# A change to a kernel

A Trainium2 kernel in raw Bass. Each change is traced through the code before it is run; then its result is given, and at the end why.

## The inputs

From the reference program:

~~~python
D_MODEL = 1024
BATCH = 1
SEQ = 256
DEPTH = 4
N_MIXERS = 3
N_A_LAYERS = (DEPTH + 2) // 3
N_B_LAYERS = (DEPTH + 1) // 3
N_C_LAYERS = DEPTH // 3
RMS_EPS = 1e-6
A_EXPAND = 128
A_HEADS = D_MODEL // A_EXPAND
A_HEAD_V = D_MODEL // A_HEADS
A_CHUNK = 64
B_HEAD_DIM = 128
B_HEADS = D_MODEL // B_HEAD_DIM
B_BLOCK = 256
B_TOPK = 3
B_QUERY_BLOCK = 128
REL_BUCKETS = 32
REL_MAX_DISTANCE = 1024
C_WINDOWS = (2, 4, 8, 16)
C_GROUPS = len(C_WINDOWS)
C_GROUP_DIM = D_MODEL // C_GROUPS
D_FF = 4 * D_MODEL
kernel_name = "hybrid_hgrn2_moba_pool_decoder"
_drawn_inputs = setup_inputs
def setup_inputs(seed: int = 0) -> dict:
    key = jax.random.key(seed)
    ks = jax.random.split(key, 16)
    def nrm(k, shape, fan_in):
        return jax.random.normal(k, shape, jnp.float32) * (fan_in ** -0.5)
    def gain(k, shape, s=0.05):
        return 1.0 + s * jax.random.normal(k, shape, jnp.float32)
    return {
        'x': jax.random.normal(ks[0], (BATCH, SEQ, D_MODEL), jnp.float32),
        'norm_mix': gain(ks[1], (DEPTH, D_MODEL)),
        'norm_mlp': gain(ks[2], (DEPTH, D_MODEL)),
        'norm_final': gain(ks[3], (D_MODEL,)),
        'a_w_in': nrm(ks[4], (N_A_LAYERS, D_MODEL, 4 * D_MODEL), D_MODEL),
        'a_lower_bound': jax.random.normal(ks[5], (N_A_LAYERS, A_HEADS * A_EXPAND), jnp.float32),
        'a_head_norm': gain(ks[6], (N_A_LAYERS, A_HEAD_V)),
        'a_w_out': nrm(ks[7], (N_A_LAYERS, D_MODEL, D_MODEL), D_MODEL),
        'b_w_qkv': nrm(ks[8], (N_B_LAYERS, D_MODEL, 3 * D_MODEL), D_MODEL),
        'b_w_out': nrm(ks[9], (N_B_LAYERS, D_MODEL, D_MODEL), D_MODEL),
        'rel_bias': 0.3 * jax.random.normal(ks[10], (REL_BUCKETS, B_HEADS), jnp.float32),
        'c_w_group': nrm(ks[11], (N_C_LAYERS, C_GROUPS, C_GROUP_DIM, C_GROUP_DIM), C_GROUP_DIM),
        'c_scale': gain(ks[12], (N_C_LAYERS, D_MODEL), 0.1),
        'mlp_w1': nrm(ks[13], (DEPTH, D_MODEL, D_FF), D_MODEL),
        'mlp_w2': nrm(ks[14], (DEPTH, D_FF, D_MODEL), D_FF),
    }
def setup_inputs(seed=0):
    import zlib
    import numpy as np
    out = dict(_drawn_inputs(seed))
    spreads = {}
    factors = {'a_lower_bound': 3.053}
    for name, (base, spread) in spreads.items():
        noise = np.random.default_rng([zlib.crc32(name.encode()), seed]).standard_normal(out[name].shape)
        drawn = base * np.exp(spread * noise) if base else spread * noise
        out[name] = __import__('jax').numpy.asarray(drawn.astype(out[name].dtype))
    for name, factor in factors.items():
        out[name] = (out[name] * factor).astype(out[name].dtype)
    return out
~~~

## The kernel

This version passes the check below. Parts that the changes do not touch are left out, as marked.

~~~python
from contextlib import ExitStack
import numpy as np
import concourse.bass as bass
from concourse import mybir
P = 128
ALU = mybir.AluOpType
ACT = mybir.ActivationFunctionType
AX = mybir.AxisListType
F32 = mybir.dt.float32
F32R = mybir.dt.float32r
U8 = mybir.dt.uint8
SEQ, D, DFF, DEPTH, HEADS, BUCKETS = 256, 1024, 4096, 4, 8, 32
KT = D // P
TT = SEQ // P
CH = 512
# ... lines 16 to 22 left out
SATURATED = 40.0
# ... lines 24 to 52 left out
class Chain:
    def __init__(self, eng, sem):
        self.eng, self.own, self.counts, self.last = eng, sem, {}, None
    def did(self, ins, sem=None, value=None):
        key = "own" if sem is None else sem.name
        self.counts[key] = self.counts.get(key, 0) + 1 if value is None else value
        ins.then_inc(self.own if sem is None else sem, 1)
        self.last = (self.own if sem is None else sem, self.counts[key])
    def settle(self, back=0):
        if self.last:
            self.eng.wait_ge(self.last[0], self.last[1] - back)
def build_decoder(nc, x, norm_mix, norm_mlp, norm_final, a_w_in, a_lower_bound, a_head_norm, a_w_out,
# ... lines 65 to 71 left out
        first_group[name] = len(groups)
        groups.extend(sources)
# ... lines 74 to 80 stand in the diff
            phase(f"in{layer}", [cols(b_w_qkv[0], n) for n in (0, 2, 1, 3, 4, 5)])
            phase(f"out{layer}", [cols(b_w_out[0], n) for n in range(2)])
# ... lines 83 to 88 left out
    for layer in range(DEPTH):
# ... lines 90 to 96 left out
    with ctx:
        def sb(name, shape, dt=F32):
            return ctx.enter_context(nc.sbuf_tensor(name, shape, dt))
        def sem(name):
            return ctx.enter_context(nc.semaphore(name))
# ... lines 102 to 108 left out
        arena = sb("arena", [P, 12800])
        arena_r = sb("arena_r", [P, 4096], F32R)
        rstd = sb("rstd", [P, SEQ])
        ident = sb("ident", [P, P])
        ones = sb("ones", [P, P])
        gains = sb("gains", [P, 90])
# ... lines 115 to 118 left out
        small = sb("small", [P, 16])
        eps_col = sb("eps_col", [P, 1])
        rcol = sb("rcol", [P, TT])
# ... lines 122 to 129 left out
        oh = arena_r[:, 0:2048].rearrange("p (a b) -> p a b", a=HEADS)
        ol = arena_r[:, 2048:4096].rearrange("p (a b) -> p a b", a=HEADS)
# ... lines 132 to 142 left out
        scratch = [(carve(6144 + 1024 * s, 512), carve(6656 + 1024 * s, 512)) for s in range(2)]
        hn_flat = hn[:, :, :].rearrange("p a b -> p (a b)")
        ff = hn_flat.rearrange("p (q t h x) -> p q t h x", q=2, t=TT, h=4)
        tree_flat = tree[:, :, :].rearrange("p q n -> p (q n)")
        att = carve(10240, 4, 3, P)
        cmb = carve(11776, 4, P)
        pick = [pick0[:, :], carve(12288, 512)]
        gz = [carve(at, 512) for at in (0, 512, 2048, 2560)]
        def halves(flat, at, m, swap, count=4 * P):
# ... lines 152 to 181 left out
        yh, yl = (w.rearrange("p (t a) b -> p t (a b)", t=TT) for w in (oh, ol))
        x_tok = carve(0, TT, D)
        y_tok = carve(0, 4, CH)
        x_plain = carve(4096, KT, SEQ)
        final_gain = carve(6144, D)
# ... lines 187 to 193 stand in the diff
        misc_pair = ctx.enter_context(nc.psum_tensor("misc", [P, 2, 512], F32))
        misc = [misc_pair[:, i, :] for i in range(2)]
        bias_dram = nc.dram_tensor("bias_rows", [HEADS, 4 * SEQ], F32, kind="Internal").ap()
        raw_in = [[sem(f"raw_in{p}{u}") for u in range(2)] for p in range(2)]
        hi_done, lo_done, down_done = sem("hi_done"), sem("lo_done"), sem("down_done")
        bank_ready, bank_free = sem("bank_ready"), sem("bank_free")
# ... lines 200 to 217 left out
        silu_z, sig_done = sem("silu_z"), sem("sig_done")
        f_z, fk_done, f_ready, tree_ready = sem("f_z"), sem("fk_done"), sem("f_ready"), sem("tree_ready")
# ... lines 220 to 228 stand in the diff
                                                 sem("p_mm"), sem("p_sb"))
        silu_done = sem("silu_done")
# ... lines 231 to 249 left out
        def free_count(layer):
            return {0: 0, 1: 14, 3: 26}[layer]
        def used(g):
            for layer in range(DEPTH):
                for name in ("in", "out", "mlp"):
# ... lines 255 to 260 left out
                    elif name != "mlp":
                        found = bank_ready, b + 2 * k + 2, 0
# ... lines 263 to 266 left out
                    else:
                        found = bank_ready, b + 2 * (k if k < 2 else (k + 1) // 2) + 2, 4
            return found
# ... lines 270 to 276 stand in the diff
            return x_plain if n == 2 * DEPTH - 1 else xT
# ... lines 278 to 285 stand in the diff
                eng.wait_ge(cross_sb, 2 * j + quad + 1)
            else:
                eng.wait_ge(g_read, 14 * j + 7 * quad + at + 1)
        @block.sync
        def _(sp):
            for half in range(2):
                cs = slice(half * CH, (half + 1) * CH)
# ... lines 293 to 366 left out
        def _(pe):
# ... lines 368 to 565 left out
            def first_group_products(g, need):
# ... lines 567 to 591 left out
                for half in range(2):
# ... lines 593 to 600 left out
                    for i in range(2):
                        mm = low(half, i)
                        if half:
                            mm.then_inc(bank_ready, 1)
                    if half == 0:
                        mm.then_inc(unit_free, 1)
            def outputs(weights, p):
# ... lines 608 to 614 left out
                mm.then_inc(o_mm, 1)
            for layer in range(DEPTH):
                n = mix_norm(layer)
                g0, b0 = first_group[f"in{layer}"], first_bank[f"in{layer}"]
                need = lambda kt, n=n: need_x(n, kt)
                j = layer // 3
                if layer % 3 == 0:
# ... lines 622 to 637 left out
                    def level_product(level):
                        if level >= 2:
                            wait_level_taken(pe, j, level - 2)
                        elif level == 0 and layer == 0:
                            pe.wait_ge(gains_sb, 2)
                        gb = acc[2 + level % 2]
                        pe.wait_ge(p_done[level // 8], 8 * j + level % 8 + 1)
                        quad, lev = divmod(level, 8)
                        if lev == 7:
                            pe.wait_ge(k_done, 14 * j + 7 * quad + 7)
                        else:
                            pe.wait_ge(k_sb, 14 * j + 7 * quad + lev + 1)
                        for h in range(4):
                            at = 1024 * quad + h * P
                            if lev == 7:
                                pk, pq = kq[:, quad, 0, h, :], qf[:, quad, 1, h, :]
                            else:
                                pk = pick[lev % 2][:, h * P:(h + 1) * P]
                                pq = halves(flat_qf, at, LEVELS[lev], True, P)
                            mm = pe.matmul(gb[:, h * P:(h + 1) * P], pk, pq, start=True, stop=True)
                        mm.then_inc(g_mm, 1)
                    def diagonal_products(quad):
                        pe.wait_ge(fk_done, 4 * j + 2 * (quad + 1))
                        pe.wait_ge(silu_done, 8 * j + 2 * (quad + 1))
                        for tile in range(TT):
                            gb = acc[tile] if quad else misc[tile]
                            for h in range(4):
                                mm = pe.matmul(gb[:, h * P:(h + 1) * P], kq[:, quad, tile, h, :], qq[:, quad, tile, h, :],
                                               start=True, stop=True)
# ... lines 667 to 701 stand in the diff
                        for q in range(2):
                            f = 2 * k + q
                            mm = t_block(go + f // 4, out_banks[k], q, f % 4, need_out, 4 * half, 4 * half + 4, (oh, ol))
                        return mm
                    asked = set()
                    def need_out(kt):
                        if kt // 2 not in asked:
                            asked.add(kt // 2)
                            pe.wait_ge(ol_done, o_count(layer) + kt // 2 + 1)
                    out_half(0, 0)
# ... lines 712 to 717 stand in the diff
                elif layer % 3 == 1:
                    pe.wait_ge(tab_in, 32)
                    pe.wait_ge(pool_const, 4)
                    pe.wait_ge(y_sb, 4 * (layer - 1) + 3)
                    pe.matmul(acc[2][0:HEADS, :], tab[:, :], bucket, start=True, stop=True).then_inc(bias_row_mm, 1)
                    def s_step(h):
                        s = acc[h % 2]
                        pe.wait_ge(bank_free, free_count(layer) + 4 * (h // 4 + 1))
# ... lines 726 to 728 left out
                        mm = pe.matmul(s[:, P:3 * P], qT[:, h, P:SEQ], kT[:, h, :], start=True, stop=True,
                                       skip_group_check=True)
# ... lines 731 to 747 left out
                    def bank_wait(k):
                        if k < 2:
                            pe.wait_ge(y_sb, 4 * (layer - 1) + k + 1)
                        elif k >= 4:
                            pe.wait_ge(bank_free, free_count(layer) + k - 1)
# ... lines 753 to 757 left out
                    pe.wait_ge(bank_free, free_count(layer) + 12)
# ... lines 759 to 761 left out
                if layer % 3 == 1:
                    go, bo = first_group[f"out{layer}"], first_bank[f"out{layer}"]
                    need_o = lambda kt, layer=layer: pe.wait_ge(ol_done, o_count(layer) + kt // 2 + 1)
# ... lines 765 to 772 left out
                elif layer % 3 == 2:
                    for c in range(2):
                        for t in range(TT):
# ... lines 776 to 791 left out
                            mm.then_inc(bank_ready, 1)
                            if (c, t) in ((0, 1), (1, 0)):
                                square_columns(n, c)
                    for k in range(4):
                        def band(i, t, y, w):
                            f, at = 2 * k + i, 1024 + k % 2 * 512 + t * SEQ
                            return pe.matmul(pool_banks[k][:, i * SEQ:(i + 1) * SEQ], y[:, t, f * P:(f + 1) * P],
                                             w[:, g0 % 2, k // 2, at:at + SEQ],
                                             start=i == 0 and t == 0 and y is yh and w is whi, stop=t == 1 and y is yl,
                                             skip_group_check=True)
# ... lines 802 to 829 left out
        def _(act):
# ... lines 831 to 833 left out
            def split_unit(g, u, it=None, n=2048, free=None):
                loads = 16 * (g // 2 + 1)
                act.wait_ge(raw_in[g % 2][u], loads if it is None else 32 * it + loads)
                if free is not None:
                    act.wait_ge(unit_free, free)
                elif g >= 2:
                    signal, at, step = used(g - 2)
                    act.wait_ge(signal, at if it is None else step * it + at)
                act.activation(whi[:, g % 2, u, 0:n], raw[:, g % 2, u, 0:n], ACT.Copy).then_inc(hi_done, 1)
# ... lines 843 to 845 left out
            def take_x(n, between={}):
                src = x_of(n)
                for f in range(KT):
# ... lines 849 to 855 left out
                    if f % 4 == 3:
                        fs = slice(f - 3, f + 1)
                        act.activation(hn[:, fs, :], src[:, fs, :], ACT.Square).then_inc(sq_ready, 1)
            def rms(n):
# ... lines 860 to 864 left out
                act.activation(rstd[:, :], rstd[:, :], ACT.Exp, scale=-0.5).then_inc(rstd_ready, 1)
# ... lines 866 to 871 left out
            def second_unit():
                act.wait_ge(raw_in[0][1], 16)
                for half, done in ((0, block_hi), (1, hi_done)):
                    at = slice(half * 1024, half * 1024 + 1024)
                    act.activation(whi[:, 0, 1, at], raw[:, 0, 1, at], ACT.Copy).then_inc(done, 1)
# ... lines 877 to 880 left out
            def turn(ins):
                ins.then_inc(gate_act, 1)
# ... lines 883 to 886 left out
            for layer in range(DEPTH):
                n = mix_norm(layer)
                g0, b0 = first_group[f"in{layer}"], first_bank[f"in{layer}"]
# ... lines 890 to 892 left out
                if layer == 2:
# ... lines 894 to 897 left out
                    for half, done in ((0, half_hi), (1, hi_done)):
                        part = slice(1024 * half, 1024 * half + 1024)
                        act.activation(whi[:, gm % 2, 0, part], raw[:, gm % 2, 0, part], ACT.Copy).then_inc(done, 1)
# ... lines 901 to 911 left out
                if layer % 3 == 0:
# ... lines 913 to 917 left out
                    def sigmoids(b):
                        act.wait_ge(f_z, 4 * j + b + 1)
                        z = scratch[b % 2][0].rearrange("p (t x) -> p t x", t=TT)
                        own = [(bank_of(ff, b), -1.0), (bank_of(kq, b), 1.0)]
                        for to, sign in own:
                            ch.did(act.activation(to.rearrange("p t h x -> p t (h x)"), z, ACT.Exp, scale=sign))
                        for to, _ in own:
                            flat = to.rearrange("p t h x -> p t (h x)")
                            ch.settle(1)
                            ch.did(act.activation(flat, flat, ACT.Ln, bias=1.0))
                        for last, (to, _) in enumerate(own):
                            ch.settle(1 - last)
                            if layer == 0:
                                flat = to.rearrange("p t h x -> p t (h x)")
                                ins = act.activation(flat, flat, ACT.Exp, scale=-1.0)
                            else:
                                for h in range(2):
                                    ins = act.activation(to[:, :, h, :], to[:, :, h, :], ACT.Exp, scale=-1.0,
# ... lines 936 to 942 stand in the diff
                        if i < 4:
                            z = bank_of(qq, i).rearrange("p t h x -> p t (h x)")
                            ch.did(act.activation(to.rearrange("p (t x) -> p t x", t=TT), z, ACT.Exp, scale=-1.0))
                        else:
                            ch.did(act.activation(to, gz[i - 4], ACT.Exp, scale=-1.0))
                        ch.settle()
                        ch.did(act.activation(to, to, ACT.Ln, bias=1.0))
                        ch.settle()
                        act.activation(to, to, ACT.Exp, scale=-1.0).then_inc(sig_done, 1)
                    def first_level(quad):
                        act.wait_ge(g_mm, 16 * j + 8 * quad + 1)
                        if quad:
                            act.wait_ge(part_done, 2 * j + 1)
                        act.activation(cmb, acc[2][:, :].rearrange("p (h x) -> p h x", h=4), ACT.Copy).then_inc(g_read, 1)
# ... lines 957 to 963 stand in the diff
                        act.wait_ge(g_mm, 16 * j + 8 * quad + 8)
                        act.wait_ge(att_zero, j + 1)
                        if quad:
# ... lines 967 to 987 stand in the diff
                            act.wait_ge(fk_done, 4 * j + 2 * quad + 2)
                            if quad:
                                act.wait_ge(g_mm, 16 * j + 7)
                        else:
                            act.wait_ge(k_done, 14 * j + 7 * quad + lev)
                            if lev >= 2:
                                act.wait_ge(g_mm, 16 * j + level - 1)
                            elif quad:
                                act.wait_ge(g_mm, 16 * j + 6)
                        m = LEVELS[lev]
                        act.activation(pick[lev % 2].rearrange("p (a s x) -> p a s x", s=2, x=m),
                                       halves(flat_k, 1024 * quad, m, False), ACT.Copy).then_inc(k_sb, 1)
                    out0 = first_group[f"out{layer}"]
                    split_unit(g0 + 2, 0, free=j + 1)
                    sigmoids(0)
                    split_unit(g0 + 2, 1)
                    sigmoids(1)
                    silu(0)
# ... lines 1006 to 1050 stand in the diff
                elif layer % 3 == 1:
                    def softmax(h):
                        act.wait_ge(smax, h + 1)
                        for t, cs in ((0, slice(0, P)), (1, slice(P, 3 * P))):
                            k = 2 * (h % 2) + t
                            ins = act.activation(probs[:, h % 2, cs], probs[:, h % 2, cs], ACT.Exp,
                                                 bias=small[:, 4 + k:5 + k], accum_out=small[:, 8 + k:9 + k])
                            ins.then_inc(sexp, 1)
                    def pt_copy(h):
                        act.wait_ge(p_mm, h + 1)
                        act.activation(pT[:, h, :], acc[2 + h % 2][:, 0:3 * P], ACT.Copy).then_inc(p_sb, 1)
# ... lines 1062 to 1069 left out
                    for p in range(4):
                        act.wait_ge(o_mm, o_count(layer) + p + 1)
                        act.activation(oh[:, 2 * p:2 * p + 2, :],
                                       o_banks[p][:, :].rearrange("p (a b) -> p a b", a=2), ACT.Copy)\
                            .then_inc(oh_done, 1)
                    split(g0 + 7)
                else:
                    for c in range(2):
                        for t in range(TT):
                            act.wait_ge(bank_ready, b0 + 2 * c + t + 1)
                            act.activation(yh[:, t, c * CH:(c + 1) * CH], acc[2 * c + t][:, :], ACT.Copy,
                                           scale=rcol[:, t:t + 1]).then_inc(yh_done, 1)
# ... lines 1082 to 1086 left out
                def hidden(par, b_at, r_at, down_at=None, first=False):
                    for i in range(2):
                        act.wait_ge(bank_ready, b_at + (i + 1))
                        if not first:
                            act.wait_ge(hh_done, r_at + (i - 1))
                        act.activation(act_u[:, i, :].rearrange("p (a b) -> p a b", a=2), up_pairs[i][:, :, SEQ:2 * SEQ],
                                       ACT.Copy).then_inc(low_sb, 1)
# ... lines 1094 to 1159 left out
        def _(dve):
            ch = Chain(dve, dve_chain)
            def split_unit(g, u, it=None, n=2048):
                at = 2 * g + u + 1
                dve.wait_ge(hi_done, at if it is None else 8 * it + at)
                dve.tensor_tensor(wlo[:, g % 2, u, 0:n], raw[:, g % 2, u, 0:n],
                                  whi[:, g % 2, u, 0:n].bitcast(F32), ALU.subtract).then_inc(lo_done, 1)
# ... lines 1167 to 1241 left out
            for layer in range(DEPTH):
                n = mix_norm(layer)
                g0, b0 = first_group[f"in{layer}"], first_bank[f"in{layer}"]
# ... lines 1245 to 1251 left out
                if layer == 2:
                    gm = g0 + 1
                    for half, done, count in ((0, half_hi, 1), (1, hi_done, 2 * gm + 1)):
                        part = slice(1024 * half, 1024 * half + 1024)
                        dve.wait_ge(done, count)
                        ins = dve.tensor_tensor(wlo[:, gm % 2, 0, part], raw[:, gm % 2, 0, part],
                                                whi[:, gm % 2, 0, part].bitcast(F32), ALU.subtract)
                    ins.then_inc(lo_done, 1)
                if layer % 3 == 0:
# ... lines 1261 to 1272 left out
                    def f_evict(b):
                        k = (0, 1, 4, 5)[b]
                        dve.wait_ge(bank_ready, b0 + k + 1)
# ... lines 1276 to 1286 left out
                    def f_c(b):
                        if layer == 3:
                            dve.wait_ge(fk_done, 4 * j + b + 1)
                            for h in range(2):
                                f = bank_of(ff, b)[:, h, :, :]
                                ins = dve.tensor_scalar(f, f, bounds[:, 3, 2 * b + h:2 * b + h + 1], None, ALU.add)
                            ch.did(ins, f_ready)
                    def q_evict(b):
                        k = (2, 3, 6, 7)[b]
                        dve.wait_ge(bank_ready, b0 + k + 1)
                        ch.did(scaled(bank_of(qq, b), hb[k % 2][:, :]), bank_free, free_count(layer) + k - 1)
                        ch.settle()
                        z = tokens_of(qq, b)
                        ch.did(dve.tensor_scalar(z, z, -SATURATED, None, ALU.max), silu_z)
                    def q_silu(b):
                        dve.wait_ge(sig_done, 8 * j + b + 1)
# ... lines 1303 to 1325 stand in the diff
                        own = slice(1024 * quad, 1024 * quad + 1024)
                        ch.did(dve.tensor_tensor(flat_qf[:, own], flat_q[:, own], hn_flat[:, own], ALU.mult), p_done[quad])
                    def operands(level):
                        quad, lev = divmod(level, 8)
                        at, m = 1024 * quad, LEVELS[lev - 1]
                        dve.wait_ge(g_mm, 16 * j + level)
# ... lines 1332 to 1334 left out
                        if lev == 7:
                            q = whole_tile(flat_qf, at + 512)
                            ch.did(dve.tensor_tensor(q, q, tile_totals(quad, 1), ALU.mult), p_done[quad])
# ... lines 1338 to 1340 left out
                    def key_operands(level):
                        quad, lev = divmod(level, 8)
                        at, m = 1024 * quad, LEVELS[lev - 1]
                        dve.wait_ge(k_sb, 14 * j + 7 * quad + lev)
                        if lev == 1:
                            dve.wait_ge(diag_mm, 4 * j + 2 * quad + 2)
                            dve.wait_ge(tree_ready, 2 * j + quad + 1)
                        ch.settle()
                        if lev == 7:
                            k = whole_tile(flat_k, at)
                            ch.did(dve.tensor_tensor(k, k, tile_totals(quad, 0), ALU.mult), k_done)
                        else:
                            k = halves(flat_k, at, m, False)
                            ch.did(dve.tensor_tensor(k, k, other_totals(quad, m, False), ALU.mult), k_done)
                    def over_heads(mask):
                        return mask.rearrange("p (h x) -> p h x", h=1).to_broadcast([P, 4, P])
                    def select(level):
                        dve.wait_ge(g_mm, 16 * j + level + 1)
                        gb = acc[2 + level % 2][:, :].rearrange("p (h x) -> p h x", h=4)
                        if level % 8 == 1:
                            dve.wait_ge(g_read, 14 * j + 7 * (level // 8) + 1)
                        ch.settle()
                        ch.did(dve.copy_predicated(cmb, over_heads(masks[:, level % 8, :]), gb), g_read)
                    def diagonals(quad):
                        if quad:
                            dve.wait_ge(o_mm, o_count(layer) + 2)
                        else:
                            dve.wait_ge(att_zero, j + 1)
                        for tile in range(TT):
                            dve.wait_ge(diag_mm, 4 * j + 2 * quad + tile + 1)
                            own = (acc if quad else misc)[tile][:, :].rearrange("p (h x) -> p h x", h=4)
                            ch.did(dve.copy_predicated(att[:, :, 2 * tile, :], over_heads(masks[:, 7, :]), own), diag_read)
                    def part_tiles(quad):
                        ch.settle()
                        ch.did(dve.copy_predicated(att[:, :, 0, :], over_heads(masks[:, 8, :]), cmb))
# ... lines 1376 to 1393 stand in the diff
                    f_evict(1)
                    f_bound(1)
                    split_unit(g0 + 2, 0)
                    column(n)
                    if layer == 0:
                        dve.wait_ge(gains_T, 2)
                        ch.did(dve.tensor_copy(gains[:, 32:90], acc[2][:, 32:90]), gains_sb)
                    q_evict(0)
                    split_unit(g0 + 2, 1)
# ... lines 1403 to 1459 stand in the diff
                    split_unit(out0 + 1, 1)
                elif layer % 3 == 1:
                    def row_max(h):
# ... lines 1463 to 1469 left out
                        ch.did(dve.tensor_tensor(probs[:, h % 2, 0:P], acc[h % 2][:, 0:P], bias_back[:, h, ::-1], ALU.add))
# ... lines 1471 to 1491 left out
                    def empty(k):
                        dve.wait_ge(bank_ready, b0 + k + 1)
# ... lines 1494 to 1497 left out
                        if c >= 4:
                            ins = dve.tensor_scalar(v[:, i, (c - 4) * CH:(c - 3) * CH], hb[i][:, :],
                                                    rcol[:, i:i + 1], None, ALU.mult)
                        elif c % 2 == 0:
                            ins = dve.scalar_tensor_tensor(out=qT[:, h:h + 2, :], in0=z, scalar=float(P) ** -0.5,
                                                           in1=r, op0=ALU.mult, op1=ALU.mult)
                        else:
                            ins = dve.tensor_tensor(kT[:, h:h + 2, :], z, r, ALU.mult)
# ... lines 1506 to 1517 left out
                    for p in range(4):
                        dve.wait_ge(oh_done, o_count(layer) + p + 1)
# ... lines 1520 to 1532 left out
                def mixed(k):
# ... lines 1534 to 1538 left out
                    if layer % 3 == 2:
                        for i in range(2):
                            f = 2 * k + i
                            ins = dve.scalar_tensor_tensor(out=xT[:, f, :], in0=pool_banks[k][:, i * SEQ:(i + 1) * SEQ],
# ... lines 1543 to 1545 left out
                    else:
                        ob = out_banks[k][:, :].rearrange("p (a b) -> p a b", a=2)
                        if layer == DEPTH - 1:
                            own = slice(SEQ - 1, P - 1, -1)
# ... lines 1550 to 1710 left out
~~~

## The check

Each version is built for the chip and then run in the instruction-level simulator with its race detector on. The run must end, and the outputs must be finite and agree with the reference within bounds. A version can fail by a data race, a semaphore race, a deadlock, NaN or inf, wrong values, a read of memory that it has not written, or a refusal by the build. The simulator fills memory that was never written with NaN and refuses most reads of bytes that still belong to an earlier tile. The race detector takes semaphore waits and drains, with what follows from them, as order. Queue order serves between TensorE's matmuls and transposes, except in the row-tile case below; on another engine it does not order a compute instruction's write after an earlier compute instruction's read, whatever the distance. It also counts as data races, when nothing orders them, two engines on one PSUM bank and 32-partition quadrant, reads included; two matmuls from different row tiles of one tiling mode into one bank and quadrant; and two Pool instructions in which different Q7 cores both read or both write the same 16 partitions, the cores being counted from each operand's start partition. A wait on an engine's compute instruction covers its earlier compute instructions. Most reads of SBUF or PSUM bytes last written under another tensor's name are refused, padding included.

## Change 1, to the kernel above

~~~diff
--- before.py
+++ after.py
@@ -74,7 +74,7 @@
     for layer in range(DEPTH):
         if layer % 3 == 0:
             j = layer // 3
-            order = [2, 0, 3, 1, 4, 5, 6, 7]
+            order = [2, 0, 3, 1, 4, 6, 5, 7]
             phase(f"in{layer}", [cols(a_w_in[j], n) for n in order])
             phase(f"out{layer}", [cols(a_w_out[j], n) for n in range(2)])
         elif layer % 3 == 1:
@@ -187,7 +187,6 @@
         gained = carve(7168, TT, CH)
         final_sq = carve(8192, TT, CH)
         final_sums, final_base, final_rstd = (arena[:, at:at + w] for at, w in ((9216, 4), (9220, 2), (9222, 2)))
-        o_r_at = [hn_flat[:, 512 * p:512 * p + 512] for p in range(4)]
         hb_pair = ctx.enter_context(nc.psum_tensor("hb", [P, 2, 512], F32))
         hb = [hb_pair[:, i, :] for i in range(2)]
         acc = [ctx.enter_context(nc.psum_tensor(f"acc{i}", [P, 512], F32)) for i in range(4)]
@@ -220,9 +219,8 @@
         p_done, k_done, k_sb, g_mm, g_read, cross_sb = ([sem("p_done0"), sem("p_done1")], sem("k_done"), sem("k_sb"), sem("g_mm"), sem("g_read"),
                                                         sem("cross_sb"))
         diag_mm, diag_read, part_done, att_zero = sem("diag_mm"), sem("diag_read"), sem("part_done"), sem("att_zero")
-        o_mm, osq_done, oms_mm, ors_done, on_done, oh_done, ol_done = (
-            sem("o_mm"), sem("osq_done"), sem("oms_mm"), sem("ors_done"), sem("on_done"), sem("oh_done"),
-            sem("ol_done"))
+        o_mm, ors_done, on_done, on_T, oh_done, ol_done = (
+            sem("o_mm"), sem("ors_done"), sem("on_done"), sem("on_T"), sem("oh_done"), sem("ol_done"))
         bias_row_mm, bias_row_sb, bias_out, bias_in, s_read = (
             sem("bias_row_mm"), sem("bias_row_sb"), sem("bias_out"), sem("bias_in"), sem("s_read"))
         s_mm, smax, sexp, sscaled, p_mm, p_sb = (sem("s_mm"), sem("smax"), sem("sexp"), sem("sscaled"),
@@ -270,7 +268,6 @@
         def o_count(layer):
             return {0: 0, 1: 4, 3: 8}[layer]
         o_banks = [misc[0], misc[1], acc[2], acc[3]]
-        ms_banks = [acc[0], acc[1], acc[0], acc[1]]
         out_banks = [misc[0], misc[1], hb[0], hb[1]]
         pool_banks = [hb[0], hb[1], acc[0], acc[1]]
         def x_of(n):
@@ -278,8 +275,10 @@
         up_pairs = [misc_pair, hb_pair]
         def ms_bank(n):
             return acc[3] if n % 2 else misc[0]
-        def level_after(quarter):
-            return quarter - 3 if 3 <= quarter <= 18 else None
+        level_at = {3: 0, 4: 1, 5: 2, 6: 3, 7: 4, 9: 5, 10: 6, 11: 7,
+                    12: 8, 13: 9, 14: 10, 15: 11, 16: 12, 17: 13, 18: 14, 19: 15}
+        def gate_bank(i):
+            return (10, 11, 14, 15)[i]
         def wait_level_taken(eng, j, level):
             quad, at = divmod(level, 8)
             if at == 7:
@@ -667,35 +666,40 @@
                             mm.then_inc(diag_mm, 1)
                     def quad_outputs(quad):
                         pe.wait_ge(part_done, 2 * j + quad + 1)
+                        pe.wait_ge(diag_read, 4 * j + 2 * quad + 2)
                         pe.wait_ge(cross_sb, 2 * j + quad + 1)
-                        pe.wait_ge(bank_free, free_count(layer) + 8 + 2 * quad)
-                        for p in (2 * quad, 2 * quad + 1):
-                            for i in range(2):
-                                h = 2 * p + i
-                                o = o_banks[p][:, i * SEQ:(i + 1) * SEQ]
+                        pe.wait_ge(bank_free, free_count(layer) + 8 + 4 * quad)
+                        for tile in range(TT):
+                            for i in range(4):
+                                h = 4 * quad + i
+                                o = o_banks[2 * quad + tile][:, i * P:(i + 1) * P]
                                 v0, v1 = (v[:, t, h * P:(h + 1) * P] for t in range(TT))
-                                pe.matmul(o, v0, att[:, h % 4, 0:2, :], start=True, stop=False, skip_group_check=True)
-                                mm = pe.matmul(o[:, P:SEQ], v1, att[:, h % 4, 2, :], start=False, stop=True,
-                                               skip_group_check=True)
+                                mm = pe.matmul(o, att[:, i, tile, :], v0, start=True, stop=tile == 0)
+                                if tile:
+                                    mm = pe.matmul(o, att[:, i, 2, :], v1, start=False, stop=True)
                             mm.then_inc(o_mm, 1)
-                    def oms_step(p):
-                        pe.wait_ge(osq_done, 4 * j + p + 1)
-                        if p < 2:
-                            pe.wait_ge(diag_read, 4 * j + 3 + p)
+                    def back_to_features(quad):
+                        pe.wait_ge(on_done, 4 * j + 2 * quad + 2)
+                        if quad == 0:
+                            pe.wait_ge(diag_read, 4 * j + 4)
                         else:
-                            pe.wait_ge(ors_done, 4 * j + p - 1)
-                        pe.matmul(ms_banks[p][:, :], ones[:, :], o_r_at[p], start=True, stop=True)\
-                            .then_inc(oms_mm, 1)
-                    also = {2: lambda: diagonal_products(0), 10: lambda: diagonal_products(1), 13: lambda: quad_outputs(0),
-                            17: lambda: (oms_step(0), oms_step(1)), 20: lambda: quad_outputs(1),
-                            22: lambda: (oms_step(2), oms_step(3))}
+                            pe.wait_ge(ol_done, o_count(layer) + 2)
+                        for i in range(2):
+                            for h in range(2):
+                                for tile in range(TT):
+                                    at = (2 * i + h) * P
+                                    mm = pe.transpose(acc[i][:, (h * TT + tile) * P:(h * TT + tile + 1) * P],
+                                                      gz[2 * quad + tile][:, at:at + P], ident[:, :])
+                            mm.then_inc(on_T, 1)
+                    also = {2: lambda: diagonal_products(0), 11: lambda: diagonal_products(1), 13: lambda: quad_outputs(0),
+                            21: lambda: (back_to_features(0), quad_outputs(1))}
                     def some_steps(quarters=[0]):
                         if quarters[0] in also:
                             also[quarters[0]]()
-                        if level_after(quarters[0]) is not None:
-                            level_product(level_after(quarters[0]))
+                        if quarters[0] in level_at:
+                            level_product(level_at[quarters[0]])
                         quarters[0] += 1
-                    for c, kind in enumerate("TTWWTT"):
+                    for c, kind in enumerate("TTWWWW"):
                         group(kind, g0 + 2 + c, 4 + 2 * c, free, need, some_steps, early=c == 2)
                     go = first_group[f"out{layer}"]
                     def out_half(k, half):
@@ -712,6 +716,7 @@
                     out_half(1, 0)
                     pe.wait_ge(bank_free, free_count(layer) + 14)
                     out_half(2, 0)
+                    back_to_features(1)
                     out_half(3, 0)
                     for k in range(4):
                         out_half(k, 1).then_inc(bank_ready, 1)
@@ -936,7 +941,10 @@
                                                          bias=bounds[:, 1, 2 * b + h:2 * b + h + 1])
                         ins.then_inc(fk_done, 1)
                     def silu(i):
-                        act.wait_ge(silu_z, 8 * j + i + 1)
+                        if i < 4:
+                            act.wait_ge(silu_z, 4 * j + i + 1)
+                        else:
+                            act.wait_ge(bank_free, free_count(layer) + gate_bank(i - 4) - 1)
                         if i >= 2:
                             act.wait_ge(silu_done, 8 * j + i - 1)
                         to = scratch[i % 2][1]
@@ -957,7 +965,7 @@
                     def v_copy(i):
                         c, t = divmod(i, 2)
                         act.wait_ge(col_ready, columns(n))
-                        act.wait_ge(bank_ready, b0 + 9 + i)
+                        act.wait_ge(bank_ready, b0 + 9 + i + 2 * c)
                         act.activation(v[:, t, c * CH:(c + 1) * CH], hb[t][:, :], ACT.Copy, scale=rcol[:, t:t + 1])\
                             .then_inc(bank_free, 1)
                     def cross_copy(quad):
@@ -967,21 +975,25 @@
                             act.wait_ge(o_mm, o_count(layer) + 2)
                         act.activation(att[:, :, 1, :], acc[3][:, :].rearrange("p (h x) -> p h x", h=4), ACT.Copy)\
                             .then_inc(cross_sb, 1)
-                    def o_squares(p):
-                        act.wait_ge(o_mm, o_count(layer) + p + 1)
-                        if p % 2 == 0:
-                            act.wait_ge(p_done[p // 2], 8 * j + 2)
-                        act.activation(o_r_at[p], o_banks[p][:, :], ACT.Square).then_inc(osq_done, 1)
-                    def o_rstd(p):
-                        act.wait_ge(oms_mm, 4 * j + p + 1)
-                        r = o_r_at[p]
-                        ch.did(act.activation(r, ms_banks[p][:, :], ACT.Ln, scale=1.0 / P, bias=eps_col[:, :]))
+                    def o_squares(quad):
+                        act.wait_ge(p_done[quad], 8 * j + 2)
+                        for tile in range(TT):
+                            act.wait_ge(o_mm, o_count(layer) + 2 * quad + tile + 1)
+                            for i in range(4):
+                                at = 8 * quad + 4 * tile + i
+                                ch.did(act.activation(hn_flat[:, P * at:P * at + P],
+                                                      o_banks[2 * quad + tile][:, i * P:(i + 1) * P], ACT.Square,
+                                                      accum_out=small[:, at:at + 1]))
+                    def o_rstd(quad):
+                        r = small[:, 8 * quad:8 * quad + 8]
+                        ch.settle()
+                        ch.did(act.activation(r, r, ACT.Ln, scale=1.0 / P, bias=eps_col[:, :]))
                         ch.settle()
                         act.activation(r, r, ACT.Exp, scale=-0.5).then_inc(ors_done, 1)
                     def o_hi(p):
-                        act.wait_ge(on_done, 4 * j + p + 1)
-                        act.activation(oh[:, 2 * p:2 * p + 2, :], gz[p].rearrange("p (a b) -> p a b", a=2),
-                                       ACT.Copy).then_inc(oh_done, 1)
+                        act.wait_ge(on_T, 4 * j + p + 1)
+                        act.activation(oh[:, 2 * p:2 * p + 2, :], acc[p % 2][:, :].rearrange("p (a b) -> p a b", a=2),
+                                       ACT.Copy, scale=gains[:, 72 + j:73 + j]).then_inc(oh_done, 1)
                     def k_pick(level):
                         quad, lev = divmod(level, 8)
                         if lev == 0:
@@ -1006,45 +1018,47 @@
                     for quarter in range(24):
                         if quarter % 2 == 0:
                             split_unit(g0 + 3 + quarter // 4, quarter // 2 % 2)
-                        if quarter in (4, 12):
-                            first_level(quarter // 8)
-                        level = level_after(quarter)
-                        if level is not None and 1 <= (level + 1) % 8 < 7:
-                            k_pick(level + 1)
-                        if quarter == 11:
+                        if quarter in (4, 13):
+                            first_level(quarter // 13)
+                        if quarter == 12:
                             cross_copy(0)
-                        if quarter in (11, 12, 14, 16):
-                            v_copy({11: 0, 12: 1, 14: 2, 16: 3}[quarter])
+                            k_pick(9)
+                        level = level_at.get(quarter - 1)
+                        if level is not None and level % 8 < 5:
+                            k_pick(level + 2)
                         if quarter == 0:
                             silu(1)
                         if quarter == 1:
                             k_pick(0)
-                        if quarter == 10:
-                            k_pick(8)
+                        if quarter == 3:
+                            k_pick(1)
                         if quarter in (2, 4):
                             sigmoids(1 + quarter // 2)
                         if quarter in (6, 8):
                             silu(quarter // 2 - 1)
+                        if quarter == 11:
+                            k_pick(8)
+                        if quarter in (11, 12):
+                            v_copy(quarter - 11)
                         if quarter == 15:
+                            silu(4)
                             o_squares(0)
+                            o_rstd(0)
+                        if quarter == 17:
+                            silu(5)
+                        if quarter == 18:
+                            v_copy(2)
+                        if quarter == 20:
+                            v_copy(3)
+                            cross_copy(1)
+                        if quarter == 22:
+                            o_hi(0)
+                            o_hi(1)
                             o_squares(1)
-                        if quarter == 22:
-                            o_squares(2)
-                            o_squares(3)
-                        if quarter in (18, 20, 22):
-                            silu(quarter // 2 - 5)
-                        if quarter == 19:
-                            cross_copy(1)
-                            o_rstd(0)
                             o_rstd(1)
-                        if quarter == 21:
-                            o_hi(0)
-                        if quarter == 22:
-                            o_hi(1)
+                            silu(6)
                     split_unit(out0 + 1, 0)
                     silu(7)
-                    o_rstd(2)
-                    o_rstd(3)
                     o_hi(2)
                     o_hi(3)
                     split_unit(out0 + 1, 1)
@@ -1303,23 +1317,20 @@
                         ch.settle()
                         ch.did(dve.tensor_tensor(tokens_of(qq, b), tokens_of(qq, b),
                                                  scratch[b % 2][1].rearrange("p (t x) -> p t x", t=TT), ALU.mult), silu_done)
-                    def gate_evict(p):
-                        if p == 0:
+                    def gate_evict(i):
+                        k = gate_bank(i)
+                        if i == 0:
                             dve.wait_ge(g_mm, 16 * j + 8)
                             dve.wait_ge(diag_mm, 4 * j + 2)
-                            dve.wait_ge(bank_free, free_count(layer) + 10)
-                        dve.wait_ge(bank_ready, b0 + 13 + p)
-                        ch.did(dve.tensor_tensor(gz[p].rearrange("p (a b) -> p a b", a=2),
-                                                 hb[p % 2][:, :].rearrange("p (a b) -> p a b", a=2),
-                                                 rstd[:, :].rearrange("p (a b) -> p a b", a=1)
-                                                 .to_broadcast([P, 2, SEQ]), ALU.mult),
-                               bank_free, free_count(layer) + 11 + p)
-                        ch.settle()
-                        ch.did(dve.tensor_scalar(gz[p], gz[p], -SATURATED, None, ALU.max), silu_z)
-                    def gate_silu(p):
-                        dve.wait_ge(sig_done, 8 * j + 5 + p)
-                        ch.settle()
-                        ch.did(dve.tensor_tensor(gz[p], gz[p], scratch[p % 2][1], ALU.mult), silu_done)
+                        if i % 2 == 0:
+                            dve.wait_ge(bank_free, free_count(layer) + k - 2)
+                        dve.wait_ge(bank_ready, b0 + k + 1)
+                        ch.did(dve.tensor_scalar(gz[i], hb[i % 2][:, :], rcol[:, i % 2:i % 2 + 1], -SATURATED,
+                                                 ALU.mult, ALU.max), bank_free, free_count(layer) + k - 1)
+                    def gate_silu(i):
+                        dve.wait_ge(sig_done, 8 * j + 5 + i)
+                        ch.settle()
+                        ch.did(dve.tensor_tensor(gz[i], gz[i], scratch[i % 2][1], ALU.mult), silu_done)
                     def factors(quad):
                         dve.wait_ge(fk_done, 4 * j + 2 * quad + 2)
                         ch.settle()
@@ -1376,18 +1387,23 @@
                         ch.did(dve.copy_predicated(att[:, :, 2, :], over_heads(masks[:, 9, :]), cmb), part_done)
                         ch.settle()
                     out0 = first_group[f"out{layer}"]
-                    def o_norm(p):
-                        dve.wait_ge(ors_done, 4 * j + p + 1)
-                        ch.settle()
-                        r = o_r_at[p]
-                        ch.did(dve.tensor_tensor(r, o_banks[p][:, :], r, ALU.mult))
-                        ch.settle()
-                        ch.did(dve.scalar_tensor_tensor(out=gz[p], in0=r, scalar=gains[:, 72 + j:73 + j], in1=gz[p],
-                                                        op0=ALU.mult, op1=ALU.mult), on_done)
+                    def o_norm(i):
+                        quad, tile = divmod(i, 2)
+                        dve.wait_ge(ors_done, 2 * j + quad + 1)
+                        ch.settle()
+                        for h in range(4):
+                            own, at = slice(h * P, h * P + P), 8 * quad + 4 * tile + h
+                            ins = dve.scalar_tensor_tensor(out=gz[i][:, own], in0=o_banks[i][:, own],
+                                                           scalar=small[:, at:at + 1], in1=gz[i][:, own],
+                                                           op0=ALU.mult, op1=ALU.mult)
+                        ch.did(ins, on_done)
                     def o_lo(p):
                         dve.wait_ge(oh_done, o_count(layer) + p + 1)
-                        ch.did(dve.tensor_tensor(ol[:, 2 * p:2 * p + 2, :], gz[p].rearrange("p (a b) -> p a b", a=2),
-                                                 oh[:, 2 * p:2 * p + 2, :].bitcast(F32), ALU.subtract), ol_done)
+                        ch.did(dve.scalar_tensor_tensor(out=ol[:, 2 * p:2 * p + 2, :],
+                                                        in0=acc[p % 2][:, :].rearrange("p (a b) -> p a b", a=2),
+                                                        scalar=gains[:, 72 + j:73 + j],
+                                                        in1=oh[:, 2 * p:2 * p + 2, :].bitcast(F32),
+                                                        op0=ALU.mult, op1=ALU.subtract), ol_done)
                     dve.wait_ge(rstd_ready, n + 1)
                     f_evict(0)
                     f_bound(0)
@@ -1403,57 +1419,61 @@
                     f_c(0)
                     f_c(1)
                     for quarter in range(24):
-                        level = level_after(quarter - 1)
                         if quarter in (6, 8):
                             q_evict(quarter // 2 - 1)
-                        if quarter in (3, 11):
-                            key_operands(1 + quarter // 11 * 8)
+                        if quarter == 3:
+                            key_operands(1)
+                        if quarter == 12:
+                            key_operands(9)
+                            part_tiles(0)
+                            diagonals(0)
+                        level = level_at.get(quarter - 1)
                         if level is not None and level % 8 != 7:
                             operands(level + 1)
                             if level % 8 < 6:
                                 key_operands(level + 2)
                             if level % 8:
                                 select(level)
-                        if quarter == 11:
-                            part_tiles(0)
-                            diagonals(0)
                         if quarter == 0:
                             q_evict(1)
                         if quarter in (2, 4):
                             f_evict(1 + quarter // 2)
                             f_bound(1 + quarter // 2)
-                        if quarter == 18:
-                            gate_evict(0)
-                        if quarter == 20:
-                            gate_evict(1)
-                        if quarter == 22:
-                            gate_evict(2)
-                        if quarter == 10:
-                            factors(1)
+                        if quarter in (14, 16):
+                            gate_evict(quarter // 2 - 7)
                         if quarter == 1:
                             q_silu(0)
                             q_silu(1)
                             factors(0)
                         if quarter in (4, 6):
                             f_c(quarter // 2)
-                        if quarter in (7, 9):
-                            q_silu(2 + quarter // 9)
-                        if quarter == 16:
+                        if quarter == 7:
+                            q_silu(2)
+                        if quarter == 10:
+                            factors(1)
+                        if quarter in (16, 18):
+                            gate_silu(quarter // 2 - 8)
+                        if quarter in (18, 20):
+                            o_norm(quarter // 2 - 9)
+                        if quarter == 20:
+                            part_tiles(1)
                             diagonals(1)
-                        if quarter == 19:
-                            part_tiles(1)
-                        if quarter in (19, 21, 23):
-                            gate_silu(quarter // 2 - 9)
-                        if quarter in (20, 21):
-                            o_norm(quarter - 20)
-                        if quarter in (22, 23):
-                            o_lo(quarter - 22)
-                        if quarter % 2:
+                        if quarter == 22:
+                            gate_evict(2)
+                        if quarter % 2 and quarter < 23:
                             split_unit(g0 + 3 + quarter // 4, quarter // 2 % 2)
+                        if quarter == 9:
+                            q_silu(3)
+                        if quarter == 22:
+                            split_unit(out0, 1)
+                        if quarter == 23:
+                            o_lo(0)
+                            o_lo(1)
+                            gate_silu(2)
+                    o_norm(2)
                     gate_evict(3)
                     split_unit(out0 + 1, 0)
                     gate_silu(3)
-                    o_norm(2)
                     o_norm(3)
                     o_lo(2)
                     o_lo(3)
~~~

### Trace

1. Hunks in order.
   - `order` swaps entries 5 and 6, so banks 10,11 carry the first gate half, 12,13 the second v half, 14,15 the second gate half.
   - `o_r_at` goes. Semaphores `osq_done`, `oms_mm` go and `on_T` comes.
   - `ms_banks` goes; `level_at` and `gate_bank` replace `level_after`.
   - PE: `quad_outputs` makes token-major outputs; `back_to_features` transposes `gz` into acc[0], acc[1]; the step table moves; kinds become "TTWWWW".
   - ACT: `silu`, `v_copy`, `o_squares` (accumulates into `small`), `o_rstd`, `o_hi`, and the schedule.
   - DVE: `gate_evict`, `o_norm`, `o_lo`, and the schedule.

2. Bank numbers. `group(kind, g0 + 2 + c, 4 + 2 * c, ...)` gives c=2: 8,9; c=3: 10,11; c=4: 12,13; c=5: 14,15. `v_copy` waits b0+9, 10, 13, 14, and `gate_evict` waits b0+11, 12, 15, 16. Each is its bank plus one. Gate half 0 lands in gz[0], gz[1] by token tile, half 1 in gz[2], gz[3].

3. `bank_free` is raised by two engines. Expected: bank k gives k-1, so ACT 7,8; DVE 9,10; ACT 11,12; DVE 13,14. Can `v_copy(2)` supply the 10 that belongs to `gate_evict(1)`? At ACT quarter 17, `silu(5)` waits `bank_free` at `gate_bank(1) - 1` = 10, and `v_copy(2)` comes at quarter 18 on the same queue. At `gate_evict(0)` and `gate_evict(2)`, the waits `k - 2` give 8 and 12. At the first handover, `silu(3)` waits `silu_z` 4j+4, raised after DVE's free 6. Every count has one possible maker.

4. Mathematics of `quad_outputs`. `att[:, i, tile, :]` has keys on partitions and queries free, so lhsT.T @ v is tokens by features. Tile 0 uses block 0 with v0; tile 1 uses block 1 with v0 plus block 2 with v1. Does a later `start=True` in the bank harm an earlier head? It clears bits, not data (the Trainium skill's PSUM page), and head i's pair is finished before head i+1 starts. The 128-column slices of four heads fill one bank exactly.

5. Waits of `quad_outputs`. Quad 0: `part_done` 2j+1, `diag_read` 4j+2, `cross_sb` 2j+1, `bank_free` +8. Quad 1: 2j+2, 4j+4, 2j+2, +12, so v's second half is copied. acc[2], acc[3] were last read by `select(14)`, covered by `part_done`, and by `cross_copy(1)`, covered by `cross_sb`.

6. `part_tiles(1)` now precedes `diagonals(1)`, which holds the `o_mm` wait. Does it overwrite `att` while quad 0 is being multiplied? `o_norm(0)`, earlier on DVE, waits `ors_done` 2j+1; ACT raises that only after `o_squares(0)` waited `o_mm` o_count+2. The write is ordered.

7. Statistics. `at = 8 * quad + 4 * tile + i` runs 0..7 and 8..15 in the 16 columns of `small`; the squares go to hn_flat 0..1023 and 1024..2047, guarded by `p_done[quad]` 8j+2 as the removed code was. `ch.settle()` stands before Ln and before Exp. The layer 1 softmax reuses its `accum_out` columns for successive heads, so the output need not start from zero. Two `ors_done` per layer match 2j+quad+1.

8. Gates. `tensor_scalar(gz, hb, rcol, -SATURATED, MULT, MAX)` takes one PSUM tensor and one pointer scalar, legal on VectorE. `rcol` was written far back on DVE with settles since. gz[0] overwrites earlier operands only after `g_mm` 16j+8 and `diag_mm` 4j+2, which PE raises after waiting on the DVE and ACT operands. `silu(4)` reads gz after `bank_free` 9, and `gate_silu` settles after `sig_done`. Scratch reuse waits `silu_done` 8j+i-1.

9. Return to features. `back_to_features(0)` waits `on_done` 4j+2 and `diag_read` 4j+4, so acc[0], acc[1] are free; quad 1 waits `ol_done` o_count+2, after both readers. Feature block 2i+h goes to columns (h*2+tile)*128, which is the [2, 256] order `o_hi` and `o_lo` view. fp32 goes into fp32 PSUM. `o_lo` follows `oh_done`, so ACT and DVE never share the bank at once. Out products into misc follow `on_done` on the PE queue; hb ones wait `bank_free` +14.

10. Deadlock by hand, level chain. `k_pick`: 0 at quarter 1, 1 at 3, 2..6 at 4..8, 8 at 11, 9 at 12, 10..14 at 13..17. `key_operands`: 1 at 3, 2..7 through 10, 9 at 12, 10..15 through 17. Each follows the pick it waits on and precedes its level product. Level 7 at PE quarter 11 needs `operands(7)` at DVE 11 and `k_done` 7 from DVE 10. Level 8 at 12 needs `factors(1)` at 10 and `select(6)` at 11. Level 9 at 13 needs `cross_copy(0)` at 12 and `operands(9)` at DVE 13. Level 15 at 18 needs `operands(15)` at DVE 18, before that quarter's gate work.

11. Does DVE quarter 14 stall on `gate_evict(0)`? It stands after `operands(10)`, `key_operands(11)`, `select(9)`. If bank 10 were ready only after PE step 15, level 11 would lack `operands(11)` from DVE 15 and the cycle would close. The W body is left out. The earlier schedule asked for bank 10 at quarter 14, and `q_evict(2)` at quarter 6 precedes `operands(3)`, needed by PE step 6, so the T group's first bank is ready by its third quarter. `first_group_products` runs both banks in half 0, then both in half 1. A like W body puts bank 10 at quarter 14 at the latest; nothing printed contradicts that.

12. Tail. DVE 22 frees bank 14 after `bank_free` 12, ACT 22 does `o_hi(0)`, `o_hi(1)`, `o_squares(1)`, `silu(6)`; DVE 23 does `o_lo(0)`, `o_lo(1)`, `gate_silu(2)`. `split_unit(out0, 1)` only moves from 23 to 22, after ACT's split. `back_to_features(1)` needs `o_norm(3)`, whose inputs are `silu(7)` and `gate_evict(3)`; DVE's `split_unit(out0 + 1, 0)` comes before that, so `out_half(2, 0)` can finish first. PE reads of gz end before `bank_ready` of the out banks.

13. No fault was found. The riskiest new access is the two-engine `bank_free` count, closed by `silu(5)`'s wait on 10; the remaining doubt is the unseen W quarter order of step 11. The forecast is a pass.

Verdict before the run: it passes the check (chance of passing: 80 in 100).

### Result

The version passed the check. It also gave the right result on a Trainium2 chip.

## Why change 1 passed

A near version failed with a data race:

~~~text
RaceCondition: Single-core race (core 0)
READ(arena) without proper synchronization with prior op WRITE(arena) which is DVE instruction #82, but this READ is only synchronized with DVE instructions through #81.
Prior Instruction I-7653 : DVE CopyPredicated wait:S[diag_mm]>=1 out=[dt.float32@arena_set+10240:[[12800, 128], [384, 4], [1, 128]]] in=[dt.uint8@masks_set+896:[[1280, 128], [0, 4], [1, 128]], dt.float32@misc_set:[[1024, 128], [1, 512]]]  update:S[diag_read]++1
[cut]
~~~

From that version to this one:

~~~diff
--- before.py
+++ after.py
@@ -667,4 +667,5 @@
                     def quad_outputs(quad):
                         pe.wait_ge(part_done, 2 * j + quad + 1)
+                        pe.wait_ge(diag_read, 4 * j + 2 * quad + 2)
                         pe.wait_ge(cross_sb, 2 * j + quad + 1)
                         pe.wait_ge(bank_free, free_count(layer) + 8 + 4 * quad)
@@ -692,5 +693,5 @@
                             mm.then_inc(on_T, 1)
                     also = {2: lambda: diagonal_products(0), 11: lambda: diagonal_products(1), 13: lambda: quad_outputs(0),
-                            21: lambda: (quad_outputs(1), back_to_features(0))}
+                            21: lambda: (back_to_features(0), quad_outputs(1))}
                     def some_steps(quarters=[0]):
                         if quarters[0] in also:
@@ -981,5 +982,5 @@
                             for i in range(4):
                                 at = 8 * quad + 4 * tile + i
-                                ch.did(act.activation(hn_flat[:, 1024 * quad + P * i:1024 * quad + P * i + P],
+                                ch.did(act.activation(hn_flat[:, P * at:P * at + P],
                                                       o_banks[2 * quad + tile][:, i * P:(i + 1) * P], ACT.Square,
                                                       accum_out=small[:, at:at + 1]))
@@ -1447,10 +1448,10 @@
                         if quarter in (4, 6):
                             f_c(quarter // 2)
-                        if quarter in (7, 9):
-                            q_silu(2 + quarter // 9)
+                        if quarter == 7:
+                            q_silu(2)
                         if quarter == 10:
                             factors(1)
-                        if quarter in (16, 17):
-                            gate_silu(quarter - 16)
+                        if quarter in (16, 18):
+                            gate_silu(quarter // 2 - 8)
                         if quarter in (18, 20):
                             o_norm(quarter // 2 - 9)
@@ -1462,4 +1463,6 @@
                         if quarter % 2 and quarter < 23:
                             split_unit(g0 + 3 + quarter // 4, quarter // 2 % 2)
+                        if quarter == 9:
+                            q_silu(3)
                         if quarter == 22:
                             split_unit(out0, 1)
~~~

The easiest place to break was the read of `att` in `quad_outputs`. On DVE `diagonals(0)` runs right after `part_tiles(0)`, so `part_done` is raised before the two `copy_predicated` writes into `att[:, :, 2 * tile, :]`. The wait `pe.wait_ge(part_done, 2 * j + quad + 1)` therefore does not cover them. The line that does is `pe.wait_ge(diag_read, 4 * j + 2 * quad + 2)`: 2 for quad 0 and 4 for quad 1 in layer 0, the count after both tiles.

The near version lacked that line. Its message names DVE #82, a `CopyPredicated` from `misc` with the mask at offset 896 (128 x 7) into arena+10240, which is `att` block 0, raising `diag_read`. The reader was synchronised only through #81, likely the `part_done` write of block 2 just before it. The reader is not named; it is likely the first `matmul` of `quad_outputs(0)` on `att[:, i, tile, :]`.

In the kernel before the change the same order stood on DVE for quad 0, and the printed `quad_outputs` had no `diag_read` wait either. There `pe.wait_ge(bank_free, free_count(layer) + 8 + 2 * quad)` asked for 8, which ACT's `v_copy(1)` raises. One such order came from PE step 12: `level_product(9)` ran there, before `quad_outputs(0)` of step 13, and its wait on `p_done[1]` for 8j+2 needs `operands(9)`, which DVE ran in quarter 12, after `diagonals(0)` in quarter 11 (the increment itself is in left-out lines). `level_at` puts level 9 at step 13, behind `quad_outputs(0)`, so that cover was lost.

The trace in hindsight. The forecast was right. Step 5 decided it by listing `diag_read` 4j+2, but it did not say that `part_done` precedes the diagonal writes. Step 10 misplaces the end of the chain. By `level_at`, `key_operands(15)` is at DVE 18, not 17, and level 15 is at PE 19, not 18, with `operands(15)` at DVE 19. So `gate_silu(1)` and `o_norm(0)` of DVE 18 come before `operands(15)`; neither waits on level 15, so no cycle follows. Step 11 rested on the left-out body of `group`; the pass settles that doubt in the simulator, and the chip's right result agrees. Step 8's "`rcol` was written far back on DVE" leans on unprinted lines. Step 9 did not treat the order of `back_to_features(0)` and `quad_outputs(1)`, and nothing printed shows whether the swap between the two versions was needed.

To carry over. When a reschedule moves writes behind the increment that a reader waits on, or moves the reader ahead of another wait that covered them, recount which writes that increment still covers, and look for a wait on the last writer's own semaphore at the reader.
